# Two-layer block with recurrent, attention and Fourier branches, gated and merged

A Trainium2 kernel in Tile, and a series of changes to it. Each change is traced through the code, then its result is given.

The kernel runs two layers; ORDER0 and ORDER1 list the order of their branch, merge and output pieces. Weights arrive by DMA in a ring of 4 raw tiles, are split into a high and a low part in rings of 3, and feed three matmuls per product into 3 main and 5 side PSUM banks. Main projections run on TensorE while side generators are stepped between matmuls according to estimated clocks. Vector and scalar work that would wait is kept as closures in held, each with the names of its tiles; elapse emits the ones that are due and settle emits those that share a tile with the next instruction. Tile orders the traced instructions by their data and gives slots, so a result exists for a reader only if its closure was traced before that reader.

## The inputs

The reference program's inputs, by name, type and shape:

~~~text
x: float32 [1, 256, 1024]
c: float32 [1, 1024]
ctx: float32 [1, 256, 1024]
c_ctx: float32 [1024]
norm_w: float32 [2, 1024]
w_ada: float32 [2, 1024, 3072]
b_ada: float32 [2, 3072]
w_in: float32 [2, 1024, 13328]
b_if: float32 [2, 16]
a_norm_w: float32 [2, 1024]
q_norm_w: float32 [2, 64]
k_norm_w: float32 [2, 64]
lambda_q1: float32 [2, 64]
lambda_k1: float32 [2, 64]
lambda_q2: float32 [2, 64]
lambda_k2: float32 [2, 64]
subln_w: float32 [2, 128]
w_a_out: float32 [2, 1024, 1024]
w_b_out: float32 [2, 1024, 1024]
w_c_out: float32 [2, 1024, 1024]
w_out: float32 [2, 1024, 1024]
~~~

## The kernel

This version passes the check below. Parts that the changes do not touch are left out, as marked.

~~~python
import math
from contextlib import ExitStack
import numpy as np
import concourse.bass as bass
import concourse.tile as tile
from concourse import mybir
from concourse._compat import with_exitstack
F32 = mybir.dt.float32
F32R = mybir.dt.float32r
ACTF = mybir.ActivationFunctionType
ALU = mybir.AluOpType
AX = mybir.AxisListType
PSUM = bass.MemoryType.PSUM
DRAM = bass.MemoryType.DRAM
D = 1024
EPS = 1e-6
DEPTH = 2
KT = 8
O_AQ, O_AK, O_AV, O_AG, O_AO, O_AZ = 0, 512, 1024, 2048, 2064, 3088
O_BQ, O_BK, O_BV, O_BZ = 4112, 5136, 6160, 7184
O_CU, O_CZ, O_MG = 8208, 9232, 10256
NGEN = 30
MAINB = 3
SIDEB = 5
RAWB = 4
WB = 3
ACTIVE = 5
LAG = 3
BACKLOG0 = 1500.0
BACKLOG1 = 1500.0
BACKLOGW = 4000.0
SEM_NS = 60.0
READY_NS = 400.0
SIDE_NS = 500.0
ORDER0 = "A0 A1 A2 A3 B0 C0 C1 B1 C2 C3 B2 M0 B3 M2 M1 W0"
ORDER1 = "A0 B0 A1 B1 A2 A3 C0 B2 B3 M0 C1 C2 C3 M1 M2 W0"
FLIP_H, FLIP_O, FLIP_K, FLIP_W = False, False, False, False
FLIPB = 12
AHEAD = ((0, 1, 1), (1, 1, 0))
TURN0 = (1, 0)
START = ((0, 4, 1), (0, 4, 1), (1, 2, 0), (1, 2, 0))
GATES = 16
GATE_HEAD = (1, 0)
S_ORDER = ((0, 1, 2, 3), (1, 0, 3, 2))
def a_parts(d, stream):
    o = S_ORDER[d]
    if stream == 0:
        return [(o[0], 0, 256, 0), (o[1], 128 * o[1], 128, 256)]
    return [(o[0], 256, 256, 0), (o[1], 256, 256, 256), (o[2], 256, 256, 512), (o[3], 128 * o[3], 128, 768)]
def shape_constants():
    n = np.arange(256)
    m = np.arange(129)
    ang = 2.0 * np.pi * ((n[:, None] * m[None, :]) % 256) / 256.0
    dft1 = np.concatenate([np.cos(ang), np.sin(ang)], axis=1).astype(np.float32)
    ang2 = 2.0 * np.pi * ((n[:128, None] * n[None, :]) % 256) / 256.0
    cos2, sin2 = np.cos(ang2), np.sin(ang2)
    dft2 = np.concatenate([cos2[:, 0::2], cos2[:, 1::2], sin2[:, 0::2], sin2[:, 1::2]], axis=1) / 512.0
# ... lines 58 to 60 left out
    col = np.tile(np.arange(64, dtype=np.float32), rows)
# ... lines 62 to 65 left out
    rope = np.concatenate([cr, cr, cc, cc, -sr, sr, -sc, sc], axis=1).astype(np.float32)
    s = np.arange(128)[:, None]
    t = np.arange(128)[None, :]
    first = np.zeros((128, 128 + 2 + 2), np.float32)
    first[:, 0:128] = t == s
    first[:, 128] = 1.0
    misc = np.zeros((128, 512), np.float32)
    misc[:, 0:128] = t >= s
    misc[:, 128:256] = t <= s
    for g in range(4):
        for j in range(2):
            first[32 * g + j, 130 + j] = 1.0
            misc[32 * g + j, 256 + 128 * j:256 + 128 * (j + 1)] = 0.5
    return {"k_dft1": dft1, "k_dft2": dft2, "k_rope": rope, "k_first": first, "k_misc": misc}
class Clocks:
    def __init__(self):
        self.t = {"pe": 0.0, "dve": 0.0, "act": 0.0, "pool": 0.0, "sync": 0.0}
        self.wrote, self.read, self.ring = {}, {}, {}
        self.held, self.at = [], []
    def later(self, due, tiles, fn):
        names = {v.name for v in tiles}
        for n in names:
            self.read.setdefault(n, {})["later"] = due + 1200
        self.held.insert(self.held.index(self.at[-1]) if self.at else len(self.held), (due, names, fn))
    def before(self):
        return self.held[:self.held.index(self.at[-1])] if self.at else list(self.held)
    def emit_held(self, q):
        while q in self.held:
            p = next(p for p in self.held if p is q or p[1] & q[1])
            if p is not q:
                self.emit_held(p)
                continue
            i = self.held.index(q)
            mark = (math.inf, set(), object())
            self.held[i] = mark
            for n in q[1]:
                self.read.get(n, {}).pop("later", None)
            self.at.append(mark)
            q[2]()
            self.at.pop()
            self.held.remove(mark)
    def settle(self, names):
        while q := next((q for q in self.before() if q[1] & names), None):
            self.emit_held(q)
    def elapse(self):
        while not self.at and (q := next((q for q in self.held if q[0] <= max(self.t["pe"], self.t["dve"])), None)):
            self.emit_held(q)
    def book(self, engine, outs, ins, cost, tail):
        start = self.t[engine]
        for n in outs + ins:
            e, at = self.wrote.get(n, (engine, 0.0))
            if e != engine:
                start = max(start, at)
        for n in outs:
            for e, at in self.read.get(n, {}).items():
                if e != engine:
                    start = max(start, at)
        self.t[engine] = end = start + cost
        for n in ins:
            self.read.setdefault(n, {})[engine] = end + SEM_NS
        for n in outs:
            self.wrote[n] = (engine, end + tail + SEM_NS)
        return end
    def clear(self, tag, bufs):
        r = self.ring.get(tag, [])
        if len(r) >= bufs:
            self.settle({r[-bufs]})
    def rotate(self, tag, bufs, name):
        r = self.ring.setdefault(tag, [])
        r.append(name)
        if len(r) > bufs:
            self.read[name] = {"": self.last(r[-1 - bufs])}
    def last(self, n):
        return max([self.wrote.get(n, ("", 0.0))[1]] + list(self.read.get(n, {}).values()))
class Paced:
    def __init__(self, engine, clocks, key):
        self.engine, self.clocks, self.key = engine, clocks, key
    def __getattr__(self, name):
        f = getattr(self.engine, name)
        def call(*a, **k):
            if self.key == "dve":
                self.clocks.elapse()
            self.clocks.settle({v.name for v in list(a) + list(k.values()) if hasattr(v, "shape") and hasattr(v, "name")})
            args = list(a) + list(k.values())
            tiles = [v for v in args if hasattr(v, "shape") and hasattr(v, "name")]
            outs = [k[o] for o in ("out", "accum_out") if o in k]
            if "out" not in k:
                outs.append(a[0])
            ins = [v for v in tiles if all(v is not o for o in outs)]
            size = [int(np.prod(v.shape[1:])) for v in tiles]
            n = max(size)
            on, rn = [o.name for o in outs], [v.name for v in ins if v.name not in ("hTh", "hTl")]
            c = self.clocks
            if name == "dma_start":
                at = c.book(self.key, [], rn, 1040 if self.key == "pool" else 60, 0)
                q = self.key + " queue"
                c.t[q] = max([at, c.t.get(q, 0.0)] + [c.last(o) for o in on]) + 4 * n * outs[0].shape[0] / 290
                for o in on:
                    c.wrote[o] = ("dma", c.t[q] + 2000)
            elif self.key == "dve":
                pointers = any(z == 1 for z in size) and n > 1
                c.book("dve", on, rn, 68 + 60 * pointers + (2.1 if "scan" in name else 1.042) * n, 95)
            elif self.key == "act":
                psum = any(v.name[:2] in ("ps", "pm") for v in ins)
                c.book("act", on, rn, (52 if psum else 93) + 0.833 * n, 125)
            else:
                c.book("pool", on, rn, 300 + (165 if "tensor_tensor" in name else 1) * n, 100)
            return f(*a, **k)
        return call
@with_exitstack
def hybrid_kernel(ctx: ExitStack, tc: tile.TileContext, t):
    nc = tc.nc
    x_in, ctx_in, out = t["x"], t["ctx"], t["out"]
    est = Clocks()
    clocks = est.t
    vector, scalar = Paced(nc.vector, est, "dve"), Paced(nc.scalar, est, "act")
    gpsimd, sync = Paced(nc.gpsimd, est, "pool"), Paced(nc.sync, est, "sync")
    const = ctx.enter_context(tc.tile_pool(name="const", bufs=1))
    wp = ctx.enter_context(tc.tile_pool(name="wp", bufs=1))
    gp = ctx.enter_context(tc.tile_pool(name="gp", bufs=1))
    sp = ctx.enter_context(tc.tile_pool(name="sp", bufs=1))
    pp = ctx.enter_context(tc.tile_pool(name="pp", bufs=1, space=PSUM))
    dp = ctx.enter_context(tc.tile_pool(name="dp", bufs=1, space=DRAM))
    ctx.enter_context(tc.manual_schedule())
    def after(ns):
        return clocks["pe"] + ns
    def when(*tiles, banks=1):
        r = est.ring.get("ps", [])
        old = r[-SIDEB:][:banks] if len(r) >= SIDEB else []
        held = [est.read[v.name]["later"] for v in tiles if "later" in est.read.get(v.name, {})]
        return max([0.0] + held + [est.wrote[v.name][1] for v in tiles if v.name in est.wrote] +
                   [est.last(n) for n in old]) + READY_NS
    uid = [0]
    normers = []
    def nm(s):
        uid[0] += 1
        return f"{s}_{uid[0]}"
    def ctile(shape, dt, tag):
        return const.tile(shape, dt, tag=tag, name=nm(tag))
    def gen(shape, dt, name):
        return gp.tile(shape, dt, tag="g", name=nm(name), bufs=NGEN)
    def gen_pair(shape, name):
        if 8 * int(np.prod(shape[1:])) <= 4128:
            p = gen([shape[0], 2] + shape[1:], F32R, name)
            return p[:, 0], p[:, 1]
        return gen(shape, F32R, name), gen(shape, F32R, name)
    def small(shape, tag, bufs=2, dt=F32):
        return sp.tile(shape, dt, tag=tag, name=nm(tag), bufs=bufs)
    def ps_main():
        est.clear("pm", MAINB)
        b = pp.tile([128, 512], F32, tag="pm", name=nm("pm"), bufs=MAINB)
        est.rotate("pm", MAINB, b.name)
        return b
    def ps_side():
        est.clear("ps", SIDEB)
        b = pp.tile([128, 512], F32, tag="ps", name=nm("ps"), bufs=SIDEB)
        est.rotate("ps", SIDEB, b.name)
        return b
    def f32(ap):
        return ap.bitcast(F32)
    def mm(o, a, b, start, stop):
        est.elapse()
        est.settle({o.name, a.name, b.name})
        n = int(np.prod(b.shape[1:]))
        ins = [v.name for v in (a, b) if v.name not in ("hTh", "hTl")]
        est.book("pe", [o.name], ins, max((n * 0.4453 + 4) * (4 if b.dtype == F32 else 1), 105) * o.shape[0] / 128 * a.shape[0] / 128, 160)
        nc.tensor.matmul(out=o, lhsT=a, rhs=b, start=start, stop=stop)
    def transpose(o, a, idn):
        est.elapse()
        est.settle({o.name, a.name})
        est.book("pe", [o.name], [a.name], 109, 160)
        nc.tensor.transpose(o, a, idn)
    def ready(*tiles):
        return max(est.wrote.get(v.name, ("", 0.0))[1] for v in tiles)
    def later(src, tiles, fn):
        est.later(ready(src), (src,) + tuple(tiles), fn)
    def split(src, hi, lo, scale=None):
        if scale is None:
            scalar.copy(hi, src)
            later(hi, (src, lo), lambda: vector.tensor_tensor(lo, src, f32(hi), op=ALU.subtract))
        else:
            scalar.activation(out=hi, in_=src, func=ACTF.Copy, scale=scale)
            later(hi, (src, lo), lambda: vector.scalar_tensor_tensor(lo, src, scale, f32(hi), op0=ALU.mult,
                                                                      op1=ALU.subtract))
    def flip_out(src, b):
        groups = src.shape[1]
        b = b.rearrange("p (b g j) -> p b g j", b=4, j=32)
        vector.transpose(out=b.rearrange("p b g j -> p g b j"), in_=src.rearrange("p g (i b) -> p g b i", b=4))
        d = dp.tile([128, 128 * groups], F32, tag="flip", name=nm("flip"), bufs=FLIPB)
        gpsimd.dma_start(out=d, in_=b.rearrange("p b g j -> p (b g j)"))
        return d
    def flip_in(d, r):
        gpsimd.dma_start(out=r.rearrange("p (a n) -> p a n", a=4), in_=d.rearrange("(a i) (b n) -> (i b) a n", a=4, b=4))
    def flip(src, name):
        r = gen([128, 128 * src.shape[1]], F32, name)
        d = flip_out(src, r)
        yield when(d)
        flip_in(d, r)
        yield when(r)
        return r
    def split_turned(r, T):
        split(r.rearrange("p (a g j) -> p g a j", a=4, j=32), *(T[:, z].rearrange("p (g a j) -> p g a j", a=4, j=32)
                                                              for z in range(2)))
    def gated(T, G):
        t4 = T.rearrange("p (a i h j) -> p h i a j", a=4, h=2, j=32)
        for h in range(2):
            g = G[:, h, :].rearrange("p (i a j) -> p i a j", a=4, j=32)
            vector.tensor_tensor(g, t4[:, h], g, op=ALU.mult)
            yield 0
    xt = {}
    def load_x(i):
        xt[i] = gen([128, 1024], F32, "xt")
        src = ctx_in if i < 2 else x_in
        r0 = 128 * (i % 2)
        sync.dma_start(out=xt[i], in_=src[0, r0:r0 + 128, :])
    first = ctile([128, 132], F32, "first")
    scalar.dma_start(out=first, in_=t["k_first"])
# ... lines 283 to 321 left out
    th = ctile([128, 16], F32, "th")
    scalar.activation(out=th, in_=ccol, func=ACTF.Tanh, scale=0.5)
    th2 = ctile([128, 16], F32, "th2")
    vector.scalar_tensor_tensor(th2, th, 1.0, ccol, op0=ALU.add, op1=ALU.mult)
# ... lines 326 to 330 left out
    slcol = ctile([128, 2], F32, "slcol")
    lam_init = [0.8 - 0.6 * math.exp(-0.3 * l) for l in range(DEPTH)]
    def param_cols():
        ps = ps_side()
        transpose(ps[:, 0:34], prow, ident[0:34, 0:34])
        vector.tensor_copy(pcol, ps[:, 0:34])
        vector.tensor_scalar(awcol, pcol[:, 16:32], 0.25, None, op0=ALU.mult)
        for l in range(DEPTH):
            vector.tensor_scalar(slcol[:, l:l + 1], pcol[:, 32 + l:33 + l], 0.5 * (1.0 - lam_init[l]), None,
                                 op0=ALU.mult)
    def rstd_of(ss, n, shape):
        gpsimd.tensor_scalar(ss, ss, 1.0 / n, EPS, op0=ALU.mult, op1=ALU.add)
        gpsimd.tensor_tensor(ss, ss, chalf.to_broadcast(shape), op=ALU.pow)
        return when(ss)
    def load_params(l):
        p = {"lamt": gen([128, 4, 64], F32, "lamt"), "bcol": small([128, 1], "bcol", 2)}
        gpsimd.memset(p["bcol"], 0.0)
        for src, dst in ((0, 0), (1, 64), (2, 32), (3, 96)):
            gpsimd.dma_start(out=p["bcol"][dst:dst + 4, :],
                                in_=t["b_if"][l, 4 * src:4 * src + 4].rearrange("(a o) -> a o", o=1))
        for i, n in enumerate(("q_norm_w", "k_norm_w")):
            wb = small([128, 64], f"wb{i}", 2)
# ... lines 353 to 357 left out
    def layer_params(l, p):
        lamt = p.pop("lamt")
        pr = gen([128, 2, 64], F32, "lampr")
        vector.tensor_tensor(pr, lamt[:, 0:4:2, :], lamt[:, 1:4:2, :], op=ALU.mult)
# ... lines 362 to 364 left out
        nlam = small([128, 1], "nlam", 2)
        vector.scalar_tensor_tensor(nlam, ls[:, 1:2], lam_init[l], ls[:, 0:1], op0=ALU.subtract, op1=ALU.subtract)
        p["nlam"] = nlam
        for i in range(2):
# ... lines 369 to 379 left out
    def ada_bias(l, piece):
        brow = gen([128, 1024], F32, "brow")
        gpsimd.memset(brow, 0.0)
        gpsimd.dma_start(out=brow[0:2, :],
                            in_=t["b_ada"][l:l + 1, 512 * piece:512 * piece + 1024].to_broadcast([2, 1024]))
        return brow
    def ada_rows(l, piece, dma):
        raws = []
        for q in range(4):
            r = gen([128, 2, 512], F32, "adaw")
            dma(out=r, in_=t["w_ada"][l, 256 * q:256 * (q + 1), 512 * piece:512 * (piece + 1)]
                .rearrange("(k p) f -> p k f", p=128))
            raws.append(r)
        return raws
    def ada_mm(raws, brow, dst):
        ps = ps_side()
        for k in range(KT):
            g = k % 4
            mm(ps[32 * g:32 * g + 32, :], sct[:, k, :], raws[k // 2][:, k % 2, :], k < 4, k >= 4)
        vector.tensor_tensor(dst, ps, brow, op=ALU.add)
    abt = {}
    def ada_cols(l, piece, rows, pc):
        for b in range(4):
            blk = 4 * piece + b
            mm(pc[:, 2 * blk:2 * blk + 2], rows[:, 128 * b:128 * (b + 1)], sel, True, True)
    def ada_finish(l, pc, ks=slice(0, 8)):
        if l not in abt:
            abt[l] = small([128, 2, 8, 2], "ab", 2)
        ab = abt[l]
        pv = pc.rearrange("p (w k j) -> p w k j", w=2, j=2)
        nw = nwcol[:, l, ks].unsqueeze(2)
        vector.tensor_copy(ab[:, 1, ks], pv[:, 0])
        vector.scalar_tensor_tensor(ab[:, 0, ks], pv[:, 1], 1.0, nw.to_broadcast([128, nw.shape[1], 2]),
                                       op0=ALU.add, op1=ALU.mult)
    def ada_gen(l, pieces):
# ... lines 415 to 428 left out
    def ada_gate_gen(l):
        rg = gen([128, 1024], F32, "grow")
        grow[l] = rg
        for p in (4, 5):
            raws = ada_rows(l, p, gpsimd.dma_start)
            if p == 4:
                brow = ada_bias(l, 4)
            yield when(*raws, brow)
            ada_mm(raws, brow[:, 512 * (p % 2):512 * (p % 2) + 512], rg[:, 512 * (p - 4):512 * (p - 3)])
            yield 0
    def gate_bc(l, c0, stm):
        gb = small([128, 256], "gb", 2)
        ps = ps_side()
        mm(ps[:, 0:256], selb[:, stm, :], grow[l][:, c0:c0 + 256], True, True)
        scalar.copy(gb, ps[:, 0:256])
        return gb
    hTh = const.tile([128, KT, 512], F32R, tag="hTh", name="hTh")
    hTl = const.tile([128, KT, 512], F32R, tag="hTl", name="hTl")
    def norm_stats(tiles):
        outs, sums = [], []
        for x_ in tiles:
            outs.append(gen([128, 1024], F32, "junk"))
            sums.append(small([128, 1], "nss", 4))
            scalar.activation(out=outs[-1], in_=x_, func=ACTF.Square, accum_out=sums[-1])
            rstd_of(sums[-1], D, [128, 1])
        for x_, o, ss in zip(tiles, outs, sums):
            vector.tensor_scalar(o, x_, ss, None, op0=ALU.mult)
        return outs
    def norm_apply(l, i, src, base):
        ab = abt[l]
        st = 0 if i < 2 else 1
        tmp = gen([128, 4, 128], F32, "ntmp")
        for k in range(4):
            kk = base + k
            if k < 2:
                scalar.activation(out=tmp[:, k, :], in_=src[:, k, :], func=ACTF.Identity,
                                     scale=ab[:, 0, kk, st:st + 1], bias=ab[:, 1, kk, st:st + 1])
            else:
                vector.tensor_scalar(tmp[:, k, :], src[:, k, :], ab[:, 0, kk, st:st + 1], ab[:, 1, kk, st:st + 1],
                                        op0=ALU.mult, op1=ALU.add)
        hi = hTh[:, base:base + 4, 128 * i:128 * i + 128]
        scalar.copy(hi, tmp)
        return lambda: vector.tensor_tensor(hTl[:, base:base + 4, 128 * i:128 * i + 128], tmp, f32(hi),
                                               op=ALU.subtract)
    def transpose_half(xs, b):
        ps = ps_side()
        v = ps.rearrange("p (k n) -> p k n", k=4)
        for k in range(4):
            transpose(v[:, k, :], xs[:, 128 * (4 * b + k):128 * (4 * b + k + 1)], ident)
        return v
    plan = []
    made = {}
    emitted = {"raw": 0, "split": 0}
    def emit_raw(i):
        est.clear("raw", RAWB)
        r = wp.tile([128, 4, 256 + GATES], F32, tag="raw", name=nm("raw"), bufs=RAWB)
        est.rotate("raw", RAWB, r.name)
        p, srcs, form = plan[i]
        c = 0
        for s, n in srcs:
            if form == "rows":
                for g in range(2):
                    sync.dma_start(out=r[:, 2 * g:2 * g + 2, c:c + n],
                                   in_=s[512 * p + 256 * g:512 * p + 256 * g + 256, :].rearrange("(p u) f -> p u f", u=2))
            else:
                sync.dma_start(out=r[:, :, c:c + n], in_=s[512 * p:512 * (p + 1), :].rearrange("(k p) f -> p k f", p=128))
            c += n
        made[i] = r[:, :, 0:c]
    def emit_split(i):
        r = made[i]
        n = r.shape[2]
        est.clear("wh", WB)
        est.clear("wl", WB)
        h = wp.tile([128, 4, 256 + GATES], F32R, tag="wh", name=nm("wh"), bufs=WB)
        lo = wp.tile([128, 4, 256 + GATES], F32R, tag="wl", name=nm("wl"), bufs=WB)
        est.rotate("wh", WB, h.name)
        est.rotate("wl", WB, lo.name)
        h, lo = h[:, :, 0:n], lo[:, :, 0:n]
        made[i] = (h, lo)
        if plan[i][2] == "cols":
            r = r.rearrange("p k (f u) -> p k u f", u=2)
            h, lo = (v.rearrange("p k (u f) -> p k u f", u=2) for v in (h, lo))
        split(r, h, lo)
    limit = [0]
    def split_to(n):
        while emitted["split"] < n:
            emit_split(emitted["split"])
            emitted["split"] += 1
        limit[0] = n
    def prefetch(i, held):
        end = min(len(plan), limit[0])
        while emitted["split"] < min(i + WB - held, end):
            while emitted["raw"] < min(emitted["split"] + RAWB, end):
                emit_raw(emitted["raw"])
                emitted["raw"] += 1
            emit_split(emitted["split"])
            emitted["split"] += 1
    cursor = [0]
    def next_piece(held=0):
        i = cursor[0]
        cursor[0] += 1
        prefetch(i, held)
        return made.pop(i)
    def wcols(w, *cols, form=None):
        srcs = [(w[:, c:c + n], n) for c, n in cols]
        plan.append((0, srcs, form))
        plan.append((1, srcs, form))
    def three(o, a, b, first, last):
        (ah, al), (bh, bl) = a, b
        mm(o, ah, bh, first, False)
        mm(o, ah, bl, False, False)
        mm(o, al, bh, False, last)
    def hslice(kt, t0, n):
        return hTh[:, kt, t0:t0 + n], hTl[:, kt, t0:t0 + n]
    def fm_chunk(rhs, evac, ntok, bank=ps_main, step=4):
# ... lines 544 to 551 left out
        for p in range(2):
            wh, wl = next_piece()
            for k0, u in [(a, b) for a in range(0, 4, step) for b in range(2)]:
                if outs[u] is None:
                    outs[u] = bank()[:, 0:ntok[u]]
                for k in range(k0, k0 + step):
                    three(outs[u], (wh[:, k, 128 * u:128 * u + 128], wl[:, k, 128 * u:128 * u + 128]),
                          rhs(u, 4 * p + k), p == 0 and k == 0 and not (shared and u == 1),
                          p == 1 and k == 3 and (u == 1 or not shared))
                    if p == 1 and k == 3 and not shared:
                        evac(u, outs[u])
                    yield
        if shared:
            for u in range(2):
                evac(u, outs[u])
    def tm_chunk(lhs, tiles, evac, single=False, step=4):
        n = 1 if single else 2
        pairs = [tiles[i:i + n] for i in range(0, len(tiles), n)]
        outs = [None] * len(pairs)
        w = {}
        todo = [(p, a, k) for p in range(2) for k in range(0, 4, step) for a in range(len(pairs))]
        if single:
            w = {p: next_piece(p) for p in range(2)}
            todo.sort(key=lambda q: q[1])
        for p, a, k0 in todo:
            if p not in w:
                w[p] = next_piece()
            wh, wl = w[p]
            pr = pairs[a]
            if outs[a] is None:
                m = wh.shape[2]
                outs[a] = ps_main()[:, 0:m * max(n, 512 // m)].rearrange("p (t f) -> p t f", f=m)
            for b, i in enumerate(pr):
                for k in range(k0, k0 + step):
                    three(outs[a][:, b, :], lhs(4 * p + k, i), (wh[:, k, :], wl[:, k, :]),
                          p == 0 and k == 0 and b == 0, p == 1 and k == 3 and b == len(pr) - 1)
                    if k == 3 and p == 1 and b == len(pr) - 1:
                        evac(a, pr, outs[a])
                    yield
    side = []
    scoring = [False]
    backlog = [0.0]
    def launch(g, tail=False):
        rec = {"g": g, "due": 0.0, "done": False, "tail": tail}
        side.insert(0 if tail else len(side), rec)
        return rec
    def step(rec):
        try:
            rec["due"] = next(rec["g"])
        except StopIteration:
            rec["done"] = True
            side.remove(rec)
    def tick():
        pe0 = clocks["pe"]
        tails = [r for r in side if r["tail"]]
        for rec in tails + [r for r in side if not r["tail"]][:ACTIVE]:
            while not rec["done"] and rec["due"] <= clocks["pe"] < pe0 + SIDE_NS and \
                    max(clocks["dve"], clocks["act"]) < clocks["pe"] + backlog[0]:
                step(rec)
    def run(g):
        for _ in g:
            tick()
    def drain(recs):
        for r in recs:
            while not r["done"]:
                step(r)
    def drain_all(states):
        for s in states:
            drain([s["rec"]])
            drain([s["tail"]] if "tail" in s else [])
    def hrhs(t0, n):
        return lambda u, kt: hslice(kt, t0, n)
    def hlhs(kt, i):
        return hTh[:, kt, 128 * i:128 * i + 128], hTl[:, kt, 128 * i:128 * i + 128]
    x_mid = dp.tile([256, 1024], F32, tag="xmid", name="xmid")
    def layer(l, P):
        last = l == DEPTH - 1
        T0 = 256 if last else 0
        NTOK = 512 - T0
        TILES = [2, 3] if last else [0, 1, 2, 3]
        NTL = len(TILES)
        w_in = t["w_in"][l]
        ST = {}
        def packed(name, i):
            if NTOK == 512:
                return gen([128, 2, NTOK], F32, name)
            if i % 2 == 0:
                ST["half", name] = gen([128, 4, NTOK], F32, name)
            return ST["half", name][:, 2 * (i % 2):2 * (i % 2) + 2, :]
        def tail(s, key, g, src):
            T = yield from flip(src, key + "T")
            yield from gated(T, s["G"])
            ST[key][g] = s["G"]
        def gates_side():
            yield when(gpad)
# ... lines 647 to 653 left out
            scalar.activation(out=e[64:128, :], in_=f, func=ACTF.Abs)
            scalar.activation(out=e[64:128, :], in_=e[64:128, :], func=ACTF.Exp, scale=-1.0)
            scalar.activation(out=e[64:128, :], in_=e[64:128, :], func=ACTF.Ln, bias=1.0)
            lm = gen([64, 2, 512], F32, "lfm")
            lf, m = lm[:, 0, :], lm[:, 1, :]
            vector.scalar_tensor_tensor(lf, f, 0.0, e[64:128, :], op0=ALU.min, op1=ALU.subtract)
            ig = pre[0:64, :]
            scan = vector.tensor_tensor_scan
            F, B = slice(0, 32), slice(32, 64)
            rev_c, rev_x = slice(255, None, -1), slice(511, 255, -1)
            scan(m[F, :], lf[F, :], ig[F, :], 0.0, op0=ALU.add, op1=ALU.max)
            yield 0
            scan(m[B, rev_c], lf[B, rev_c], ig[B, rev_c], 0.0, op0=ALU.add, op1=ALU.max)
            scan(m[B, rev_x], lf[B, rev_x], ig[B, rev_x], m[B, 0:1], op0=ALU.add, op1=ALU.max)
            Rc, Rx = gen([64, 384], F32, "Rc"), gen([64, 896], F32, "Rx")
            at = gen([64, 512], F32, "at")
            def cum(p, rev, o, src, init):
                n = src.shape[-1]
                if rev:
                    o, src = o[:, ::-1], src[:, ::-1]
                scan(o, cones[p, :].to_broadcast([32, n]), src, init, op0=ALU.mult, op1=ALU.add)
            for p, d in ((F, 0), (B, 1)):
                pc = {q[0]: q for q in a_parts(d, 0)}
                for st, t0, n, o in a_parts(d, 1):
# ... lines 678 to 687 left out
                    yield 0
                    vector.tensor_tensor(at[p, 128 * st:128 * st + 128], ig[p, 128 * st:128 * st + 128], own,
                                            op=ALU.subtract)
                for z, Rz in ((0, Rc), (1, Rx)):
                    for st, t0, n, o in a_parts(d, z):
                        vector.tensor_tensor(Rz[p, o:o + n], Rz[p, o:o + n], m[p, t0:t0 + n], op=ALU.subtract)
            dR = dp.tile([8, 1280], F32, tag="dR", name=nm("dR"), bufs=2)
            for z in range(2):
                if not last:
                    gpsimd.dma_start(out=dR[4 * z:4 * z + 4, 0:384], in_=Rc[32 * z:32 * z + 4, :])
                gpsimd.dma_start(out=dR[4 * z:4 * z + 4, 384:1280], in_=Rx[32 * z:32 * z + 4, :])
            ST["dR"] = dR
            yield when(at, m)
            acol = small([128, 4, 2, 4], "acol", 1)
            ecol = small([128, 4, 2, 4], "ecol", 1)
            for src, dst, ex in ((at, acol, False), (m, ecol, True)):
                ps = ps_side()
                v = ps[:, 0:256].rearrange("p (i c) -> p i c", c=64)
                for i in range(4):
                    transpose(v[:, i, :], src[:, 128 * i:128 * i + 128], ident[0:64, 0:64])
                v = v.rearrange("p i (d c) -> p i d c", d=2)[:, :, :, 0:4]
                if ex:
                    scalar.activation(out=dst, in_=v, func=ACTF.Exp, scale=-1.0)
                else:
                    vector.tensor_scalar(dst, v, -1.0, None, op0=ALU.mult)
            ST["acol"], ST["ecol"] = acol, ecol
        def a_proj(h):
            s = {}
            def oz():
                G = packed("Ga", h)
                to = gen([128, 2, NTOK], F32, "to")
                def evo(u, ps):
                    scalar.activation(out=to[:, u, :], in_=ps, func=ACTF.Tanh, scale=0.5)
                yield from fm_chunk(hrhs(T0, NTOK), evo, NTOK)
                def evz(u, ps):
                    scalar.activation(out=G[:, u, :], in_=ps, func=ACTF.Tanh, scale=0.5)
                    def finish():
                        vector.scalar_tensor_tensor(G[:, u, :], G[:, u, :], 1.0, ps, op0=ALU.add, op1=ALU.mult)
                        vector.scalar_tensor_tensor(G[:, u, :], to[:, u, :], 1.0, G[:, u, :], op0=ALU.add, op1=ALU.mult)
                    later(G, (ps, to), finish)
# ... lines 728 to 737 left out
            def evv(a, pr, ps):
                n = len(pr)
                split(ps[:, 0:n, 0:256], vh[:, pr[0]:pr[0] + n, 0:256], vl[:, pr[0]:pr[0] + n, 0:256])
                if gates:
                    scalar.copy(gpad[:, pr[0], :].rearrange("p (b a x) -> p a b x", a=2, b=2)[:, :, :, 0:4],
                                ps[:, 0, 256:256 + GATES].rearrange("p (a b x) -> p a b x", a=2, b=2))
# ... lines 744 to 750 left out
            def ev(u, ps):
                if u == 0:
                    split(ps, qkh[:, 0, 0:NTOK], qkl[:, 0, 0:NTOK])
                else:
                    split(ps, qkh[:, 1, :], qkl[:, 1, :], scale=128.0 ** -0.5)
            def rhs(u, kt):
                return hslice(kt, T0, NTOK) if u == 0 else hslice(kt, 0, 512)
# ... lines 758 to 774 left out
        def a_side(h):
# ... lines 776 to 780 left out
            def load_R(z, d):
                Rt = gen([128, 896], F32, "Rb")
                o, n = (0, 384) if z == 0 else (384, 896)
                gpsimd.dma_start(out=Rt[:, 0:n], in_=dR[4 * d + h:4 * d + h + 1, o:o + n].to_broadcast([128, n]))
                return Rt
            units = [(z, d) for z in ((1,) if last else (0, 1)) for d in range(2)]
            Rn = {0: load_R(*units[0])}
            if last:
                St = gen([128, 4, NTOK], F32, "S")
                S = [St[:, j, :] for j in range(4)]
            else:
                St = [gen([128, 2, NTOK], F32, "S") for _ in range(2)]
                S = [St[j // 2][:, j % 2, :] for j in range(4)]
# ... lines 794 to 798 left out
                def finish(j=j, ps=ps):
                    scalar.copy(S[j], ps[:, 0:NTOK])
                    if j in TILES:
                        c = 128 * j - T0
                        vector.tensor_tensor(Sd[:, j], ps[:, c:c + 128].unsqueeze(1).to_broadcast([128, 2, 128]), mask,
                                                op=ALU.mult)
                later(ps, (S[j], Sd), finish)
                yield when()
            H = gen([128, 4, 256], F32, "H")
            rr = small([128, 2, 4, 1], "rr", 4)
            def weigh(ui):
# ... lines 810 to 812 left out
                R = Rn.pop(ui)
# ... lines 814 to 841 left out
                def finish():
                    r = rr[:, d, i, :]
                    vector.tensor_scalar(r, ps[:, 256:257], -1.0, ecol[:, i, d, h:h + 1], op0=ALU.mult, op1=ALU.max)
                    vector.tensor_tensor(r, r, ps[:, 256:257], op=ALU.max)
                    vector.reciprocal(r, r)
                    if d == 0:
                        later(r, (ps, H), lambda: scalar.activation(out=H[:, i, :], in_=ps[:, 0:256], func=ACTF.Copy, scale=r))
                    else:
                        vector.scalar_tensor_tensor(H[:, i, :], ps[:, 0:256], r, H[:, i, :], op0=ALU.mult, op1=ALU.add)
# ... lines 851 to 883 left out
        def b_proj(g):
            s = {}
            if last:
                QO = gen([128, 2, NTL, 256], F32, "Q")
                Q, s["O"] = QO[:, 0], QO[:, 1]
            else:
                Q = gen([128, NTL, 256], F32, "Q")
            K = gen([128, 4, 256], F32, "K")
            def evq(a, pr, ps):
                scalar.copy(Q[:, 2 * a:2 * a + 2, :], ps)
            def evk(a, pr, ps):
                scalar.copy(K[:, 2 * a:2 * a + 2, :], ps)
# ... lines 896 to 898 left out
            def evv(a, pr, ps):
                for hd in range(2):
                    split(ps[:, :, 128 * hd:128 * hd + 128], vt[hd][:, 2 * a:2 * a + 2, 0:128],
                          vt[hd][:, 2 * a:2 * a + 2, 128:256])
# ... lines 903 to 906 left out
            G = packed("Gb", g)
            def evz(u, ps):
                scalar.activation(out=G[:, u, :], in_=ps, func=ACTF.Tanh, scale=0.5)
                later(G, (ps,), lambda: vector.scalar_tensor_tensor(G[:, u, :], G[:, u, :], 1.0, ps, op0=ALU.add,
                                                                     op1=ALU.mult))
# ... lines 912 to 933 left out
        def b_side(g):
# ... lines 935 to 959 left out
            def qk_load(hd):
                (dk, dq), b = flips[hd]
                flip_in(dk, b[:, 0:512])
                flip_in(dq, b[:, 512:512 + NTOK])
                return b
# ... lines 965 to 972 left out
            def qk_transpose(X, nt, n, name):
                T = gen([128, 2, n], F32R, name)
# ... lines 975 to 983 left out
            O = (s["O"] if last else gen([128, NTL, 256], F32, "O")).rearrange("p t (h f) -> p t h f", h=2)
# ... lines 985 to 1008 left out
            def w_transpose(Pt, n):
                W = gen([128, 2, 512], F32R, "W")
# ... lines 1011 to 1026 left out
                def finish():
                    scalar.activation(out=o, in_=ps[:, 0:128], func=ACTF.Copy, scale=r)
                    later(o, (ps, os_), more)
                def more():
                    vector.scalar_tensor_tensor(o, ps[:, 128:256], r, o, op0=ALU.mult, op1=ALU.add)
                    later(o, (os_,), square)
                def square():
                    junk = small([128, 256], "junk", 1)[:, 0:128]
                    scalar.activation(out=junk, in_=o, func=ACTF.Square, accum_out=os_[:, 2 * i + hd:2 * i + hd + 1])
# ... lines 1036 to 1038 left out
            for it in items + [None] * LAG:
# ... lines 1040 to 1048 left out
                if len(pend) == LAG or it is None and pend:
                    cur = pend.pop(0)
                    yield cur[3]
                    W = w_transpose(cur[2], cur[4])
# ... lines 1053 to 1097 left out
        def c_proj(g):
            s = {}
            Uh, Ul = gen_pair([128, NTL, 256], "U")
            def evu(a, pr, ps):
                F = gen([128, 2, 384], F32, "fold")
                scalar.copy(F[:, :, 256:384], ps[:, :, 128:256])
                for c, op in ((0, ALU.add), (128, ALU.subtract)):
                    vector.tensor_tensor(F[:, :, c:c + 128], ps[:, :, 0:128], F[:, :, 256:384], op=op)
                split(F[:, :, 0:256], Uh[:, 2 * a:2 * a + 2, :], Ul[:, 2 * a:2 * a + 2, :])
# ... lines 1107 to 1110 left out
            G = packed("Gc", g)
            def evz(u, ps):
                scalar.activation(out=G[:, u, :], in_=ps, func=ACTF.Tanh, scale=0.5)
                later(G, (ps,), lambda: vector.scalar_tensor_tensor(G[:, u, :], G[:, u, :], 1.0, ps, op0=ALU.add,
                                                                     op1=ALU.mult))
            yield from fm_chunk(hrhs(T0, NTOK), evz, NTOK)
            s["G"] = G
        def c_side(g):
# ... lines 1119 to 1144 left out
            for eh in range(2):
# ... lines 1146 to 1153 left out
                YQ = gen([128, ns, 386], F32, "YQ")
# ... lines 1155 to 1162 left out
        yacc = {}
        def merge(states, ahead, key, first, final):
            ys = {}
            def split_y(q):
# ... lines 1167 to 1176 left out
            def spread(g, every):
                for n, _ in enumerate(g):
                    q = len(ys)
                    if q < 4 and q in ST[key] and n % every == 0:
                        split_y(q)
                    yield
            def gate(dd):
                tt = packed("mt", dd)
                tts[dd] = tt
                def evm(u, ps):
                    scalar.activation(out=tt[:, u, :], in_=ps, func=ACTF.Tanh, scale=0.5)
                yield from spread(fm_chunk(hrhs(T0, NTOK), evm, NTOK), 3)
# ... lines 1189 to 1201 left out
                def evz(u, ps, tt=tt, dd=dd):
                    if first:
                        vector.scalar_tensor_tensor(yacc[dd][:, u, :], tt[:, u, :], 1.0, ps, op0=ALU.add, op1=ALU.mult)
                        return
                    vector.scalar_tensor_tensor(tt[:, u, :], tt[:, u, :], 1.0, ps, op0=ALU.add, op1=ALU.mult)
                    vector.tensor_tensor(yacc[dd][:, u, :], yacc[dd][:, u, :], tt[:, u, :], op=ALU.add)
                    if final:
                        split(yacc[dd][:, u, :], yfin[dd][0][:, u, :], yfin[dd][1][:, u, :])
                def rhs(u, kt):
                    while len(ys) <= kt // 2:
                        split_y(len(ys))
                    yh, yl = ys[kt // 2]
                    return yh[:, kt % 2, :], yl[:, kt % 2, :]
# ... lines 1215 to 1219 left out
            def lhs(kt, i):
                yh, yl = yfin[kt // 2]
                c = 128 * i - T0
                return yh[:, kt % 2, c:c + 128], yl[:, kt % 2, c:c + 128]
# ... lines 1224 to 1296 left out
    def load_brow(pr):
        brow.append(gen([128, 2, 2, 256], F32, "brow"))
        gpsimd.memset(brow[pr], 0.0)
        for w in range(2):
            c = 1024 * w + 512 * pr
            gpsimd.dma_start(out=brow[pr][0:2, :, w, :], in_=t["b_ada"][0:1, c:c + 512]
                             .rearrange("o (q f) -> o q f", q=2).to_broadcast([2, 2, 256]))
# ... lines 1304 to 1308 left out
    evacs = []
    def turn(q, hold=False):
        xT[q] = gen([128, 2, 512], F32, "xT")
        for k in range(2):
            ps = ps_side()
            for i in range(4):
                transpose(ps[:, 128 * i:128 * i + 128], xs[i][:, 128 * (2 * q + k):128 * (2 * q + k + 1)], ident)
            evacs.append((xT[q][:, k, :], ps))
        if not hold:
            turned()
    def turned():
        while evacs:
            scalar.copy(*evacs.pop(0))
# ... lines 1322 to 1365 left out
    L = layer(0, P0)
    def do(L, l, kind, i):
        ST = L["ST"]
# ... lines 1369 to 1410 left out
    L = layer(1, P1)
# ... lines 1412 to 1418 left out
_INS = ["x", "c", "ctx", "c_ctx", "norm_w", "w_ada", "b_ada", "w_in", "b_if", "a_norm_w", "q_norm_w", "k_norm_w",
        "lambda_q1", "lambda_k1", "lambda_q2", "lambda_k2", "subln_w", "w_a_out", "w_b_out", "w_c_out", "w_out"]
def kernel(**inputs):
# ... lines 1422 to 1427 left out
    for n, a in given.items():
        arrays[f"in_{n}_dram"] = a
        aps[n] = nc.dram_tensor(f"in_{n}_dram", a.shape, mybir.dt.from_np(a.dtype), kind="ExternalInput").ap()
    aps["out"] = nc.dram_tensor("out_0_dram", (1, 256, D), F32, kind="ExternalOutput").ap()
# ... lines 1432 to 1436 left out
~~~

## The check

Each version is built for the chip and then run in the instruction-level simulator with its race detector on. The run must end, and the outputs must be finite and agree with the reference within bounds. A version can fail by a data race (a PSUM bank conflict among them), a semaphore race, a deadlock, NaN or inf, wrong values, a read of memory that it has not written, or a refusal by the build. The simulator fills memory that was never written with NaN and refuses most reads of bytes that still belong to an earlier tile. Tile gives a tile its slot at its first write; tiles of one tag take their slots in the order in which the code first writes them, while other ready work may be reordered; a deadlock over slots is found when the kernel is built.

## Change 1, to the kernel above

This one passes the check and is taken as given; a later change starts from it.

~~~diff
--- before.py
+++ after.py
@@ -33,10 +33,10 @@
 READY_NS = 400.0
 SIDE_NS = 500.0
 ORDER0 = "A0 A1 A2 A3 B0 C0 C1 B1 C2 C3 B2 M0 B3 M2 M1 W0"
-ORDER1 = "A0 B0 A1 B1 A2 A3 C0 B2 B3 M0 C1 C2 C3 M1 M2 W0"
-FLIP_H, FLIP_O, FLIP_K, FLIP_W = False, False, False, False
+ORDER1 = "A0 B0 A1 B1 A2 A3 C0 B2 B3 M0 C1 C2 C3 M2 M1 W0"
+FLIP_H, FLIP_O, FLIP_K, FLIP_W = True, True, True, True
 FLIPB = 12
-AHEAD = ((0, 1, 1), (1, 1, 0))
+AHEAD = ((0, 1, 1), (1, 1, 1))
 TURN0 = (1, 0)
 START = ((0, 4, 1), (0, 4, 1), (1, 2, 0), (1, 2, 0))
 GATES = 16
@@ -81,14 +81,14 @@
     def __init__(self):
         self.t = {"pe": 0.0, "dve": 0.0, "act": 0.0, "pool": 0.0, "sync": 0.0}
         self.wrote, self.read, self.ring = {}, {}, {}
-        self.held, self.at = [], []
+        self.held, self.at = [], None
     def later(self, due, tiles, fn):
         names = {v.name for v in tiles}
         for n in names:
             self.read.setdefault(n, {})["later"] = due + 1200
-        self.held.insert(self.held.index(self.at[-1]) if self.at else len(self.held), (due, names, fn))
-    def before(self):
-        return self.held[:self.held.index(self.at[-1])] if self.at else list(self.held)
+        self.held.insert(self.at if self.at is not None else len(self.held), (due, names, fn))
+        if self.at is not None:
+            self.at += 1
     def emit_held(self, q):
         while q in self.held:
             p = next(p for p in self.held if p is q or p[1] & q[1])
@@ -96,20 +96,21 @@
                 self.emit_held(p)
                 continue
             i = self.held.index(q)
-            mark = (math.inf, set(), object())
-            self.held[i] = mark
+            self.held.pop(i)
             for n in q[1]:
                 self.read.get(n, {}).pop("later", None)
-            self.at.append(mark)
+            at, self.at = self.at, i
             q[2]()
-            self.at.pop()
-            self.held.remove(mark)
+            self.at = at
+    def first_held(self, test):
+        return next((q for q in self.held if test(q)), None)
     def settle(self, names):
-        while q := next((q for q in self.before() if q[1] & names), None):
+        while q := self.first_held(lambda q: q[1] & names):
             self.emit_held(q)
     def elapse(self):
-        while not self.at and (q := next((q for q in self.held if q[0] <= max(self.t["pe"], self.t["dve"])), None)):
-            self.emit_held(q)
+        if self.at is None:
+            while q := self.first_held(lambda q: q[0] <= max(self.t["pe"], self.t["dve"])):
+                self.emit_held(q)
     def book(self, engine, outs, ins, cost, tail):
         start = self.t[engine]
         for n in outs + ins:
~~~

## Change 2, on top of change 1

~~~diff
--- before.py
+++ after.py
@@ -243,11 +243,10 @@
     def split(src, hi, lo, scale=None):
         if scale is None:
             scalar.copy(hi, src)
-            later(hi, (src, lo), lambda: vector.tensor_tensor(lo, src, f32(hi), op=ALU.subtract))
+            vector.tensor_tensor(lo, src, f32(hi), op=ALU.subtract)
         else:
             scalar.activation(out=hi, in_=src, func=ACTF.Copy, scale=scale)
-            later(hi, (src, lo), lambda: vector.scalar_tensor_tensor(lo, src, scale, f32(hi), op0=ALU.mult,
-                                                                      op1=ALU.subtract))
+            vector.scalar_tensor_tensor(lo, src, scale, f32(hi), op0=ALU.mult, op1=ALU.subtract)
     def flip_out(src, b):
         groups = src.shape[1]
         b = b.rearrange("p (b g j) -> p b g j", b=4, j=32)
@@ -481,7 +480,6 @@
     made = {}
     emitted = {"raw": 0, "split": 0}
     def emit_raw(i):
-        est.clear("raw", RAWB)
         r = wp.tile([128, 4, 256 + GATES], F32, tag="raw", name=nm("raw"), bufs=RAWB)
         est.rotate("raw", RAWB, r.name)
         p, srcs, form = plan[i]
~~~

The change makes split issue its vector subtraction at once instead of holding it through later, and drops est.clear("raw", RAWB) from emit_raw. Two things are to be checked: whether no held closure still reads an earlier raw tile when emit_raw reuses its slot, and whether each subtraction into lo is emitted after every held closure that writes its src or still uses lo.

prefetch calls emit_raw while `emitted["raw"] < min(emitted["split"] + RAWB, end)`. With RAWB = 4, prefetch makes raw i only when i - 4 < emitted["split"], so piece i - 4 has been through emit_split. There `split(r, h, lo)` reads the raw tile, and both of its instructions are now traced before split returns; `made[i] = (h, lo)` has replaced the raw view. No split closure carries a raw name any longer, so the dropped est.clear had nothing to settle, and Tile orders the DMA into the slot after the two traced reads.

The subtraction goes through Paced.call, which settles the names of lo, src and hi before the engine is called. settle repeats first_held until no entry shares a name, so entries that a closure adds are emitted as well. A held writer of src and a held user of lo are therefore traced first. For weights, `est.clear("wl", WB)` still stands, and prefetch's emit_split(j), with j < i + WB - held, takes the slot of piece j - 3 < i - held.

Verdict: it passes the check.

Result: the version passed the check.

## Change 3, to the kernel above

~~~diff
--- before.py
+++ after.py
@@ -33,10 +33,10 @@
 READY_NS = 400.0
 SIDE_NS = 500.0
 ORDER0 = "A0 A1 A2 A3 B0 C0 C1 B1 C2 C3 B2 M0 B3 M2 M1 W0"
-ORDER1 = "A0 B0 A1 B1 A2 A3 C0 B2 B3 M0 C1 C2 C3 M1 M2 W0"
-FLIP_H, FLIP_O, FLIP_K, FLIP_W = False, False, False, False
+ORDER1 = "A0 B0 A1 B1 A2 A3 C0 B2 B3 M0 C1 C2 C3 M2 M1 W0"
+FLIP_H, FLIP_O, FLIP_K, FLIP_W = True, True, True, True
 FLIPB = 12
-AHEAD = ((0, 1, 1), (1, 1, 0))
+AHEAD = ((0, 1, 1), (1, 1, 1))
 TURN0 = (1, 0)
 START = ((0, 4, 1), (0, 4, 1), (1, 2, 0), (1, 2, 0))
 GATES = 16
@@ -143,9 +143,6 @@
     def __getattr__(self, name):
         f = getattr(self.engine, name)
         def call(*a, **k):
-            if self.key == "dve":
-                self.clocks.elapse()
-            self.clocks.settle({v.name for v in list(a) + list(k.values()) if hasattr(v, "shape") and hasattr(v, "name")})
             args = list(a) + list(k.values())
             tiles = [v for v in args if hasattr(v, "shape") and hasattr(v, "name")]
             outs = [k[o] for o in ("out", "accum_out") if o in k]
@@ -192,9 +189,7 @@
     def when(*tiles, banks=1):
         r = est.ring.get("ps", [])
         old = r[-SIDEB:][:banks] if len(r) >= SIDEB else []
-        held = [est.read[v.name]["later"] for v in tiles if "later" in est.read.get(v.name, {})]
-        return max([0.0] + held + [est.wrote[v.name][1] for v in tiles if v.name in est.wrote] +
-                   [est.last(n) for n in old]) + READY_NS
+        return max([0.0] + [est.wrote[v.name][1] for v in tiles if v.name in est.wrote] + [est.last(n) for n in old]) + READY_NS
     uid = [0]
     normers = []
     def nm(s):
@@ -212,7 +207,6 @@
     def small(shape, tag, bufs=2, dt=F32):
         return sp.tile(shape, dt, tag=tag, name=nm(tag), bufs=bufs)
     def ps_main():
-        est.clear("pm", MAINB)
         b = pp.tile([128, 512], F32, tag="pm", name=nm("pm"), bufs=MAINB)
         est.rotate("pm", MAINB, b.name)
         return b
~~~

The change removes elapse and settle from Paced calls, the held term from when, and est.clear from ps_main, and alters ORDER1, the FLIP_ flags and AHEAD. Two things are to be checked: whether every held closure on a tile such as G, H or o is emitted before a vector, scalar, gpsimd or sync instruction needs its result, and whether each pm bank's held readers are emitted before ps_main's next tile takes that bank.

After the change only mm and transpose call elapse and settle; besides them, est.clear settles the ps, raw, wh and wl rings. A Paced call books its time and goes straight to `f(*a, **k)`. In b_side, finish registers more, due 185 ns after the Activation engine ends (125 + SEM_NS), and more registers square, due 155 ns after the Vector engine ends. square alone fills column `2 * i + hd` of os_ through accum_out. when(os_) no longer counts closures held on os_, and drain ignores due times altogether. An elementwise read of os_ thus neither waits for nor emits the last item's chain: while that chain is held, the read is traced first, and square follows it. The read meets a column that nothing has written.

For the pm banks, `est.clear("pm", MAINB)` settled the tile three banks back. Without it that order is unguarded, a second fault. Where each u has its own bank, 24 matmuls, about 232 ns each at 512 columns, pass from one fm_chunk to the next before evac(0)'s bank returns, each starting with est.elapse(), so this place is not the first to break; os_ is.

Verdict: it reads memory that it has not written, or goes out of bounds.

Result: the version read memory that it had not written, or went out of bounds.

~~~text
RuntimeError: Attempt to read data for sbuf tensor os_465_3273 (id: 348) accessed memory that's partially uninitialized
~~~

## Change 4, to the kernel above

~~~diff
--- before.py
+++ after.py
@@ -86,30 +86,28 @@
         names = {v.name for v in tiles}
         for n in names:
             self.read.setdefault(n, {})["later"] = due + 1200
-        self.held.insert(self.held.index(self.at[-1]) if self.at else len(self.held), (due, names, fn))
-    def before(self):
-        return self.held[:self.held.index(self.at[-1])] if self.at else list(self.held)
-    def emit_held(self, q):
-        while q in self.held:
-            p = next(p for p in self.held if p is q or p[1] & q[1])
-            if p is not q:
-                self.emit_held(p)
-                continue
-            i = self.held.index(q)
-            mark = (math.inf, set(), object())
-            self.held[i] = mark
+        self.held.append((due, names, fn))
+    def emit_held(self, chosen):
+        pick, names = [], set()
+        for q in reversed(self.held):
+            if q in chosen or q[1] & names:
+                pick.insert(0, q)
+                names |= q[1]
+        for q in pick:
+            self.held.remove(q)
+        for q in pick:
             for n in q[1]:
                 self.read.get(n, {}).pop("later", None)
-            self.at.append(mark)
             q[2]()
-            self.at.pop()
-            self.held.remove(mark)
     def settle(self, names):
-        while q := next((q for q in self.before() if q[1] & names), None):
-            self.emit_held(q)
+        chosen = [q for q in self.held if q[1] & names]
+        if chosen:
+            self.emit_held(chosen)
     def elapse(self):
-        while not self.at and (q := next((q for q in self.held if q[0] <= max(self.t["pe"], self.t["dve"])), None)):
-            self.emit_held(q)
+        now = max(self.t["pe"], self.t["dve"])
+        chosen = [q for q in self.held if q[0] <= now]
+        if chosen:
+            self.emit_held(chosen)
     def book(self, engine, outs, ins, cost, tail):
         start = self.t[engine]
         for n in outs + ins:
~~~

The change makes later() always append to held, and makes settle and elapse choose closures once, which emit_held removes together with their predecessors before running any. Two things are to be checked: whether closures that later() adds during a batch, such as more and square, are emitted before the next use of their tiles, and whether nested settle or elapse calls keep tile order against removed closures not yet run.

finish ends with `later(o, (ps, os_), more)`, and more ends with `later(o, (os_,), square)`. Both calls append to held while emit_held walks a `pick` list fixed beforehand. settle and elapse compute `chosen` once and call emit_held once, so one pass moves the last closure in pick by one link only. An instruction that reads os_ gets exactly one settle from Paced.call. With the last item's finish held, that settle emits at most finish and leaves more; with more held, it leaves square. The instruction is issued next, while column `2 * i + hd`, which square's accum_out fills, has no write traced before it. The read takes os_ partly unwritten.

Nested calls see only `self.held`, from which the whole batch has been removed, so an added square runs ahead of another item's removed more on os_. Their columns differ, and this changes no value. A second fault is that est.clear on a ps bank also leaves more behind, still reading the bank. Five banks go round before that, with an elapse at each mm, while the os_ read has its single pass, so os_ breaks first.

Verdict: it reads memory that it has not written, or goes out of bounds.

Result: the version read memory that it had not written, or went out of bounds.

~~~text
RuntimeError: Attempt to read data for sbuf tensor os_453_3229 (id: 337) accessed memory that's partially uninitialized
~~~
